# A change to a kernel

A Trainium2 kernel in raw Bass. Each change is traced through the code before it is run; then its result is given, and at the end why.

## The inputs

From the reference program:

~~~python
D_MODEL = 2048
BATCH = 1
SEQ = 256
DEPTH = 2
N_HEADS_MLA = 8
QK_NOPE_DIM = 128
QK_ROPE_DIM = 64
V_HEAD_DIM = 128
Q_LORA_RANK = 512
KV_LORA_RANK = 256
D_MLA = N_HEADS_MLA * V_HEAD_DIM
ROPE_THETA = 10000.0
Q_BLOCK = 128
POOL_WINDOWS = (2, 4, 8, 16)
N_POOL_GROUPS = 4
POOL_GROUP_DIM = 128
D_POOL = N_POOL_GROUPS * POOL_GROUP_DIM
N_CONV_HEADS = 4
CONV_HEAD_DIM = 128
D_CONV = N_CONV_HEADS * CONV_HEAD_DIM
CONV_WIDTH = 3
D_MIX = D_MLA + D_POOL + D_CONV
SPLIT_SIZES = (Q_LORA_RANK, KV_LORA_RANK, QK_ROPE_DIM, D_MLA, D_POOL, D_POOL, D_CONV, D_CONV, D_CONV, D_CONV)
D_IN_PROJ = sum(SPLIT_SIZES)
LN_EPS = 1e-5
RMS_EPS = 1e-6
DEEPNORM_ALPHA = (2 * DEPTH) ** 0.25
DEEPNORM_BETA = (8 * DEPTH) ** -0.25
DEPTH_2 = 1
HEAD_DIM = D_MODEL // 16
FOX_HEADS = 6
SWA_HEADS = 6
SWA_KV_HEADS = 2
MEM_HEADS = 4
MEM_LEN = 256
WINDOW = 128
D_FF = 5632
EPS = 1e-6
NEG_INF = -1e30
FOX_W = FOX_HEADS * HEAD_DIM
SWA_Q_W = SWA_HEADS * HEAD_DIM
MEM_W = MEM_HEADS * HEAD_DIM
def setup_inputs(seed=0):
    out = dict(first_inputs(seed))
    for name, value in second_inputs(seed + 1).items():
        if name != "x":
            out[name + "_2"] = value
    return out
def setup_inputs(seed=0):
    import zlib
    import numpy as np
    out = dict(_drawn_inputs(seed))
    spreads = {}
    factors = {'emb_ln_g': 4.604,
     'emb_ln_b': 4.037,
     'q_norm_g': 8.0,
     'kv_norm_g': 8.0,
     'pool_scale': 3.94,
     'b_out': 18.048,
     'ln_g': 3.582,
     'ln_b': 2.944,
     'ffn1_norm_2': 6.46,
     'mix_norm_2': 6.278,
     'mem_norm_2': 8.0,
     'fox_q_gain_2': 8.0,
     'fox_k_gain_2': 8.0,
     'swa_q_gain_2': 8.0,
     'swa_k_gain_2': 8.0,
     'swa_sinks_2': 31.352,
     'mem_q_gain_2': 8.0,
     'mem_k_gain_2': 8.0,
     'ffn2_norm_2': 7.394}
    for name, (base, spread) in spreads.items():
        noise = np.random.default_rng([zlib.crc32(name.encode()), seed]).standard_normal(out[name].shape)
        drawn = base * np.exp(spread * noise) if base else spread * noise
        out[name] = __import__('jax').numpy.asarray(drawn.astype(out[name].dtype))
    for name, factor in factors.items():
        out[name] = (out[name] * factor).astype(out[name].dtype)
    return out
~~~

## The kernel

This version passes the check below. Parts that the changes do not touch are left out, as marked.

~~~python
from contextlib import ExitStack
import numpy as np
import concourse.bass as bass
from concourse import mybir
F32 = mybir.dt.float32
F32R = mybir.dt.float32r
I32 = mybir.dt.int32
ALU = mybir.AluOpType
ACT = mybir.ActivationFunctionType
AX = mybir.AxisListType
P = 128
D = 2048
S = 256
KT = D // P
TB = S // P
DEPTH = 2
HEADS = 8
ROPE = 64
# ... lines 19 to 22 left out
FOX, SWA, SWA_KV, MEM = 6, 6, 2, 4
# ... lines 24 to 29 left out
QUAD = 32
# ... lines 31 to 35 left out
ALPHA = (2 * DEPTH) ** 0.25
MLA_SCALE = (128 + ROPE) ** -0.5
# ... lines 38 to 50 left out
for _name, _width in (
        ("emb_g", KT), ("emb_b", KT), ("ffn1_g", KT), ("mix_g", KT), ("mem_g", KT), ("ffn2_g", KT),
        ("ln_g", DEPTH * KT), ("ln_b", DEPTH * KT), ("b_out", DEPTH * KT),
        ("q_g", DEPTH * KQ), ("kv_g", DEPTH * KKV), ("pool_s", DEPTH * GROUPS), ("conv", DEPTH * 3 * GROUPS),
# ... lines 55 to 63 left out
def plan():
    regions = []
    for layer in range(DEPTH):
# ... lines 67 to 98 left out
        r.layer = int(r.name[-1]) if r.name[-1].isdigit() else 0
# ... lines 100 to 141 left out
    at = r.g0 + (s - r.s0) * r.groups
# ... lines 143 to 146 left out
N_OF = {n: i for i, n in enumerate(NORMS)}
# ... lines 148 to 164 left out
MLA_ALL = DEPTH * HEADS
# ... lines 166 to 168 left out
MIX_ORDER = [(2, 0, 1, 3)] * DEPTH + [(0, 1, 2, 3)]
def layer_steps(layer):
    steps = {}
    def put(slot, *step):
        for name, first in (("in_a", 0), ("uq", 16), ("uk", 20), ("uv", 21), ("in_b", 23), ("in_c", 31),
                            ("pool", 33), ("in_d", 34), ("out", 48)):
            r = REG[f"{name}{layer}"]
            if first <= slot < first + r.n:
                steps.setdefault((r.name, slot - first), []).append(step)
    if layer == 0:
        put(7, "tables")
        put(8, "clear_key")
        put(14, "memory_squares", 0)
        put(15, "memory_squares", 1)
        put(16, "memory_scale")
    put(8, "lat_square", layer)
    put(9, "lat_fold", layer)
    put(9, "lat_sum", layer)
    put(10, "lat_scale", layer)
# ... lines 188 to 195 stand in the diff
        head_steps(put, layer * HEADS + h, slot, slot + 4)
    for g in range(GROUPS):
        put(24 + 2 * g if g < 3 else 31, "pool", layer, g)
        put(25 + 2 * g, "silu", layer, 8 + g, 9 + g)
        put(33 + 4 * g, "silu", layer, 12 + g, 13 + g)
        put(34 + 4 * g, "conv", layer, g)
    for slot, c in zip((44, 45), MIX_ORDER[layer]):
        put(slot, "mix_split", layer, c)
    ln = f"ln{layer}"
    put(48 + 4, "shift", ln)
    put(48 + 5, "moments", ln, 0)
    put(48 + 8, "moments", ln, 1)
    put(48 + 12, "moments", ln, 2)
    for n in range(4):
# ... lines 210 to 214 left out
def mix_steps():
    steps = {}
    def put(slot, *step):
        where = (("nat0", slot) if slot < 8 else ("heads", slot - 8) if slot < 28 else ("nat1", slot - 28)
                 if slot < 32 else ("mixout", slot - 32))
        steps.setdefault(where, []).append(step)
# ... lines 221 to 229 left out
    for n, slot in enumerate((10, 11, 12, 13, 14, 15, 18, 19, 20, 21, 22, 23, 26, 27, 30, 30)):
        head_steps(put, MLA_ALL + n, slot, slot + 3 if n < FOX0 + 2 else 32)
    for slot, c in ((25, 0), (29, 1), (31, 2), (32, 3)):
        put(slot, "mix_split", DEPTH, c)
# ... lines 234 to 238 left out
def ffn_steps():
# ... lines 240 to 242 left out
    for n, step in enumerate((("memory_heads", 0), ("memory_heads", 1), ("memory_variance",), ("memory_root",),
# ... lines 244 to 248 left out
    def put(r, slot, *step):
        if slot >= r.n:
            r, slot = REGIONS[REGIONS.index(r) + 1], slot - r.n
        steps.setdefault((r.name, slot), []).append(step)
    for r in REGIONS:
        for e in range(r.n // WIDE if r.wide else 0):
# ... lines 255 to 257 left out
            for n, cut in enumerate(zip(moves, moves[1:])):
# ... lines 259 to 267 left out
for _l in range(DEPTH):
# ... lines 269 to 275 left out
for _l in range(DEPTH):
# ... lines 277 to 281 left out
def build(nc, t):
    with ExitStack() as ctx:
        cursor = [(nc.sbuf_base + 31) // 32 * 32]
        def at(name, shape, dt, offset=None):
            size = int(np.prod(shape[1:])) * 4
            if offset is None:
                offset = cursor[0]
                cursor[0] += (size + 31) // 32 * 32
            return nc.alloc_sbuf_tensor_at(name, shape, dt, offset=offset)
        raw = at("raw", [P, RAW, 16 * P], F32)
        high = at("high", [P, SPLIT, 16 * P], F32R)
        low = at("low", [P, SPLIT, 16 * P], F32R)
        xs = at("xs", [P, KT, 2 * S], F32R)
        x_at = cursor[0]
# ... lines 296 to 302 stand in the diff
        KB = 1024
        affine_ab = at("affine", [P, 4, 2 * S], F32, work)
        mem_tok = at("mem_tok", [P, TB, D], F32, work + 20 * KB)
        square = at("square", [P, KT, S], F32, work + 16 * KB)
        mixs = at("mixs", [P, KT, 2 * S], F32R, work)
        moment = at("moment", [P, 2 * S], F32, work + 32 * KB)
        moment_sq = at("moment_sq", [P, S], F32, work + 34 * KB)
        rows = at("rows", [P, 3, D], F32, work + 8 * KB)
        z = at("z", [P, TB, D], F32, work + 46 * KB)
        late_moment = at("late_moment", [P, 2 * S], F32, work + 46 * KB)
        wide_sq = at("wide_sq", [P, 2, WIDE_TILES, S], F32, work + 48 * KB)
        hidden = at("hidden", [P, CT, 2 * S], F32R, work)
        lat = at("lat", [P, 8, S], F32, work)
        v_mla = at("v_mla", [P, TB, HEADS * P], F32, work)
        lats = at("lats", [P, KQ + KKV, 2 * S], F32R, work + 8 * KB)
        pooled = at("pooled", [P, GROUPS, 2 * S], F32R, work + 8 * KB)
        rope_b = at("rope_b", [P, HEADS // 2, S], F32, work + 8 * KB)
        branch = at("branch", [P, 4, S], F32, work + 32 * KB)
        q = at("q", [P, 12, S], F32, work + 20 * KB)
# ... lines 322 to 328 stand in the diff
        decay = at("decay", [P, FOX, S], F32, work + 32 * KB)
        one_hot = at("one_hot", [P, FOX, P], F32, work + 38 * KB)
        cum_rows = at("cum_rows", [P, S], F32, work + 41 * KB)
        lowsum = at("lowsum", [P, 2, S], F32)
        memh_at = cursor[0]
        memh = at("memh", [P, KT // 2, 2 * S], F32R, memh_at)
        mem_b = at("mem_b", [P, KT // 2, 2 * S], F32, memh_at)
        wide_turn = at("wide_turn", [P, WIDE_TILES, S], F32, memh_at)
        key_high = at("key_high", [P, S], F32R)
        silu_g = at("silu_g", [P, S], F32)
        up = at("up", [P, S], F32)
        prod = at("prod", [P, S], F32)
        unit_at = cursor[0]
        unit_silu = at("unit_silu", [P, TB, S], F32, unit_at)
        unit_prod = at("unit_prod", [P, TB, S], F32, unit_at + 2 * KB)
        unit_turn = at("unit_turn", [P, 2, S], F32, unit_at + 4 * KB)
        wide_nat = at("wide_nat", [P, TB, 512], F32, unit_at + 6 * KB)
        prob = at("prob", [P, 2, TB, S], F32)
        turned = at("turned", [P, TURNED, TB, S], F32)
        assert cursor[0] == memh_at + 16 * KB
# ... lines 349 to 368 left out
        pos = at("pos", [P, S], I32, work + 38 * KB)
        ang = at("ang", [P, 5, S], F32, work + 39 * KB)
        assert cursor[0] <= nc.sbuf_usable_end, cursor[0] - nc.sbuf_usable_end
# ... lines 372 to 378 left out
        def sem(name):
            return ctx.enter_context(nc.semaphore(name))
# ... lines 381 to 391 left out
        mem_in = [sem(f"mem_in{n}") for n in range(DEPTH)]
# ... lines 393 to 402 left out
            sem(n) for n in ("shifted_by", "moments_in", "sumsq", "variance", "root"))
        split_h = sem("split_h")
        token_scale = sem("token_scale")
        split_l = sem("split_l")
        embedded = sem("embedded")
        unit_there, ln_scaled, z_second, z_pool = (sem(n) for n in ("unit_there", "ln_scaled", "z_second", "z_pool"))
        first_in = [sem(f"first_in{n}") for n in range(4)]
        angles, tables = sem("angles"), sem("tables")
        silu_done, hidden_done = sem("silu_done"), sem("hidden_done")
        unit_half, unit_turned, unit_high = sem("unit_half"), sem("unit_turned"), sem("unit_high")
        unit_scaled = sem("unit_scaled")
        wide_out, wide_turned, wide_added, wide_squared, wide_folded = (
            sem(n) for n in ("wide_out", "wide_turned", "wide_added", "wide_squared", "wide_folded"))
        lat_folded = sem("lat_folded")
# ... lines 417 to 423 stand in the diff
        scores_done, shifted, exps, probs, turns, turned_s, mixed, head_out = (
            sem(n) for n in ("scores_done", "shifted", "exps", "probs", "turns", "turned_s", "mixed", "head_out"))
        sink_exp = sem("sink_exp")
        pair_done = sem("pair_done")
        head_sq, head_var, head_root, head_normed, head_turned = (
            sem(n) for n in ("head_sq", "head_var", "head_root", "head_normed", "head_turned"))
        first_half = sem("first_half")
        logit_rows = sem("logit_rows")
        wf_split, logits, logit_in, soft_exp, soft_ln, logf, cum_sum, cum_done, decay_sum, decay_done = (
            sem(n) for n in ("wf_split", "logits", "logit_in", "soft_exp", "soft_ln", "logf", "cum_sum", "cum_done",
                             "decay_sum", "decay_done"))
        mix_final, mix_h, mix_l = sem("mix_final"), sem("mix_h"), sem("mix_l")
        def p_(name, i=0, n=1):
            o, w = AT[name]
# ... lines 438 to 444 left out
        def walk(eng, slot, between, chain=None):
# ... lines 446 to 544 left out
        def mix_split(name):
            return {"out0": 0, "out1": 1}.get(name)
# ... lines 547 to 607 left out
        def head_spec(n):
            if n < MLA_ALL:
                h = n % HEADS
                rope = (rope_first, rope_late)[h // 4][:, h % 4, :]
# ... lines 612 to 617 left out
            if m < FOX0:
                h = m - SWA0
                kv = h // (SWA // SWA_KV)
                return "swa", h, [(feat[:, MEM + SWA_KV + h, :], feat[:, MEM + kv, :])], [
                    v_nat[:, b, kv * P:(kv + 1) * P] for b in range(TB)], 4 + (h - 2) % SWA
            h = m - FOX0
            k_at = MEM + SWA_KV + SWA + 4 * (h // 2) + h % 2
# ... lines 625 to 665 left out
        def _(eng):
            cut = AT["upto"][0]
            for n in range(2 * TB):
                b, w = n // 2, slice(n % 2 * D // 2, (n % 2 + 1) * D // 2)
                eng.dma_start(x_tok[:, b, w], t["x"][:, b, w]).then_inc(x_in[n], 16)
            eng.dma_start(par[:, 0:cut], t["par"][:, 0:cut]).then_inc(par_in, 16)
            def slot(r, k, i):
# ... lines 673 to 676 left out
                if i is None and s < 2:
                    for n in range(2) if s == 0 else []:
                        for m in range(2):
                            w = slice(8 * P * n, 8 * P * (n + 1))
                            eng.dma_start(raw[:, m, w], t[r.array][m, :, w]).then_inc(first_in[2 * m + n], 16)
                else:
                    w = slice(0, sum(pieces_of(r, k)) * P)
                    eng.dma_start(raw[:, s % RAW, w], t[r.array][val(r.a0 + k, 4, i), :, w]).then_inc(loaded[s % RAW], 16)
                if r.name[:4] == "in_b" and k == 1:
                    eng.wait_ge(stored, REG[f"uk{r.layer}"].t0)
                    for a in range(0, P, ROPE // 2):
                        b = a ^ (ROPE // 2)
                        eng.dma_start(rope_b[a:a + ROPE // 2, :, :], q[b:b + ROPE // 2, HEADS:, :]).then_inc(swapped, 16)
                if r.name[:4] == "in_a" and k == 12:
                    eng.wait_ge(stored, r.t0 + 7)
                    for a in range(0, P, ROPE // 2):
                        b = a ^ (ROPE // 2)
                        eng.dma_start(lat[a:a + ROPE // 2, 7, :], lat[b:b + ROPE // 2, 6, :]).then_inc(kr_swapped, 16)
# ... lines 695 to 718 left out
        def _(eng):
# ... lines 720 to 739 left out
            def slot(r, k, i):
# ... lines 741 to 752 left out
                def bank_free(tile, per):
                    if r.name[:3] == "mem" and tile >= TB:
                        eng.wait_ge(turned_s, HEADS * (r.layer + 1))
# ... lines 756 to 784 left out
                if r.name in TOGETHER and k == 0:
# ... lines 786 to 791 left out
                    for b, n in order:
                        at_ = slice(b * P, (b + 1) * P)
                        if r.name == "in_a0" and n == 0 and b in (4, 8):
                            turn_chunk("emb", b // 4 + 1)
                        if r.name == "mixout":
# ... lines 797 to 799 left out
                            if b % 4 == 0 and n == 0:
                                eng.wait_ge(mix_l, 4 * DEPTH + b // 4 + 1)
# ... lines 802 to 819 left out
                elif r.kind == "unit":
# ... lines 821 to 829 left out
                    for piece in range(2):
                        piece_ready(piece)
                        for b in range(TB):
                            for c in range(per):
# ... lines 834 to 837 left out
                                w = slice(at_, at_ + 512)
# ... lines 839 to 868 left out
                elif r.kind == "down":
                    half = k % 2
                    eng.wait_ge(hidden_done, r.hidden0 + HALF * (half + 1))
                    a = bank_free(k // 2, 2) if not half else acc_of(r, r.t0 + k // 2)
                    if k == 4:
                        eng.wait_ge(wide_out, 2 * r.wide0)
                    for first, end in ((0, 8), (8, 11)) if k == 0 else ((b, b + 1) for b in range(HALF)):
                        for b in range(first, end):
                            if b in (0, r.pieces[0]):
                                piece_ready(int(b > 0))
                            product_high(a, hl(b)[0], hidden[:, HALF * half + b, :], half == 0 and b == 0)
                        for b in range(first, end):
                            last = product_low(a, hl(b)[1], hidden[:, HALF * half + b, :], half == 1 and b == HALF - 1)
# ... lines 882 to 905 left out
                elif r.kind == "uv":
                    piece_ready(0)
                    piece_ready(1)
                    for b in range(TB):
                        a = bank_free(TB * k + b, 0)
                        for c in range(KKV):
                            w = slice(column_of(r, c), column_of(r, c) + 512)
# ... lines 913 to 915 left out
                else:
                    group, q_ = natural_at(r, k)
                    for piece in range(2):
# ... lines 919 to 923 left out
                        for b in range(TB):
                            tile = TB * group + b
                            a = bank_free(tile, 0) if q_ == 0 and piece == 0 else bank_of(r, tile)
                            for c in range(2 * piece, 2 * piece + 2):
                                w = slice(c * 512, (c + 1) * 512)
# ... lines 929 to 952 left out
            def do(kind, *a):
# ... lines 954 to 959 left out
                elif kind == "memory_feature":
                    eng.wait_ge(mem_normed, TB)
                    for h in range(MEM):
# ... lines 963 to 966 left out
                elif kind == "feature":
                    c, half = a
                    if c == 0 and half == 0:
                        eng.wait_ge(variance, N_OF["mix"] + 1)
                    eng.wait_ge(head_normed, TB * (c + 1))
                    if c or half:
                        eng.wait_ge(pair_done, 2 + 2 * c + half)
                    for n in range(2):
                        for b in range(TB):
                            last = eng.transpose(sums[:, n * S + b * P:n * S + (b + 1) * P],
                                                 heads_in(b)[:, (2 * half + n) * P:(2 * half + n + 1) * P], ident)
# ... lines 978 to 1004 left out
                elif kind == "decay":
                    pair = a[0]
                    eng.wait_ge(cum_done, 1)
                    if pair:
                        eng.wait_ge(decay_done, pair)
                    for n in range(2):
                        last = eng.matmul(head_ps[1][:, n * S:(n + 1) * S], one_hot[0:FOX, 2 * pair + n, :], cum_rows[0:FOX, :],
                                          start=True, stop=True)
                    last.then_inc(decay_sum, 1)
                elif kind == "scores":
                    n = a[0]
                    what, h, qk, _, _ = head_spec(n)
                    if n >= 2:
                        eng.wait_ge(shifted, TB * (n - 1))
# ... lines 1019 to 1025 stand in the diff
                        eng.wait_ge(pair_done, 2 + p + 1)
                    for b in range(TB):
                        for m, (qc, kc) in enumerate(qk):
                            w = keys_seen(what, b)
                            last = eng.matmul(score[n % 2][:, b, 0:w], qc[:, b * P:(b + 1) * P], kc[:, 0:w],
                                              start=(m == 0), stop=(m == len(qk) - 1))
                    last.then_inc(scores_done, 1)
                elif kind == "turn":
                    n = a[0]
                    eng.wait_ge(probs, 2 * n + 2)
                    if n:
                        eng.wait_ge(turned_s, n)
                    for b, c in blocks_seen(head_spec(n)[0]):
                        last = eng.transpose(turn_ps[:, c, b * P:(b + 1) * P], prob[:, n % 2, b, c * P:(c + 1) * P], ident)
                    last.then_inc(turns, 1)
# ... lines 1041 to 1095 left out
        def _(eng):
            def split_high(piece, r, k, i):
# ... lines 1098 to 1104 left out
                to = column_of(r, piece)
                eng.activation(high[:, s % SPLIT, to:to + n * P],
                               raw[:, s % RAW, at_:at_ + n * P], ACT.Copy).then_inc((highs_a, highs_b)[piece], 1)
            def slot(r, k, i):
# ... lines 1109 to 1125 left out
                for nth, (tile, per, prod_, pper) in enumerate(done + [(None,) * 4]):
# ... lines 1127 to 1146 left out
                    eng.activation(lowsum_of(r, T), acc_of(r, T)[:, S:2 * S], ACT.Copy,
# ... lines 1148 to 1162 left out
            def hidden_high(r, k, i):
                eng.wait_ge(unit_turned, ups_till(r, k, i))
                eng.activation(hidden_pair(r, k, i)[:, :, 0:S], unit_turn[:, :, :], ACT.Copy).then_inc(unit_high, 1)
            def wide_copies(r, k, i):
# ... lines 1167 to 1169 left out
                for b in range(TB):
# ... lines 1171 to 1174 left out
                    eng.activation(wide_nat[:, b, :], unit_bank(r, k, b), ACT.Copy, scale=0.5).then_inc(wide_out, 1)
            def natural_out(r, k, tile, prod_):
# ... lines 1177 to 1191 left out
                eng.activation(natural_dest(r, tile)[:, 0:S], bank_of(r, tile)[:, 0:S], ACT.Copy, scale=scale)\
# ... lines 1193 to 1204 left out
            def moments(name, c):
                eng.wait_ge(shifted_by, LAYER_NORMS.index(name))
                for b in range(TB):
                    chunk_there(eng, name, c, b)
                    src = token_major(name)[:, b, 512 * c:512 * (c + 1)]
                    for m, func in enumerate((ACT.Identity, ACT.Square)):
# ... lines 1211 to 1213 left out
            def layer_norm(name, fill):
# ... lines 1215 to 1238 left out
                for j in range(KT // 2):
# ... lines 1240 to 1261 left out
                    if name == "ln1":
                        for kt in range(2 * j - 2, 2 * j + 2):
# ... lines 1264 to 1267 left out
                            eng.activation(xs[:, kt, 0:S], x[:, kt, :], ACT.Copy, scale=p_("ffn1_g", kt)).then_inc(split_h, 1)
                        continue
                    eng.wait_ge(embedded, KT // 2 * n + j + 1)
                    eng.activation(xs[:, 2 * j - 2:2 * j, 0:S], halves_of(affine[(j - 1) % 4]), ACT.Copy).then_inc(split_h, 2)
                    eng.wait_ge(embedded_v, KT // 2 * n + j + 1)
                    eng.activation(xs[:, 2 * j:2 * j + 2, 0:S], halves_of(affine[j % 4]), ACT.Copy).then_inc(split_h, 2)
# ... lines 1274 to 1283 left out
            def second_scaled(name, c):
                eng.wait_ge(ln_scaled, LAYER_NORMS.index(name) + 1)
                w = slice(512 * c, 512 * (c + 1))
                eng.activation(z[:, 1, w], token_major(name)[:, 1, w], ACT.Identity, bias=ln_bias[:, 1:2], scale=ln_inv[:, 1:2])\
                    .then_inc(z_second, 1)
            def whole_squares():
                for n in range(2 * TB):
                    b, w = n // 2, slice(n % 2 * D // 2, (n % 2 + 1) * D // 2)
# ... lines 1292 to 1295 left out
            def do(kind, *a):
                if kind == "factor":
                    take_root(a[0])
                elif kind == "shift":
                    name = a[0]
                    for b in range(TB):
                        chunk_there(eng, name, 0, b)
                        accumulate(accumulations(name, b), ACT.Copy, token_major(name)[:, b, 0:512], ln_first[:, b:b + 1])
                elif kind == "moments":
                    moments(*a)
                elif kind == "memory":
                    for n in range(*a):
                        src, to, gain, there = memory_tile(n)
                        eng.wait_ge(there, 16)
                        eng.activation(to[:, 0:S], src, ACT.Copy, scale=gain).then_inc(mem_h, 1)
# ... lines 1311 to 1320 left out
                elif kind == "memory_heads":
                    b = a[0]
                    eng.wait_ge(stored, REG["mem1"].t0 + 2 * TB)
                    for n in range(MEM):
# ... lines 1325 to 1329 left out
                elif kind == "memory_key":
                    eng.wait_ge(mem_turned, 1)
                    for half, bank_ in enumerate(head_ps):
                        eng.activation(memk[:, 2 * half:2 * half + 2, :], halves_of(bank_), ACT.Copy, scale=p_("mem_k"))\
# ... lines 1334 to 1338 left out
                elif kind == "gain":
# ... lines 1340 to 1342 left out
                        wait_added(eng, REG[source], kt)
                    else:
                        eng.wait_ge(stored, REG[source].t0 + kt + 1)
                    if kt == 0:
                        eng.wait_ge(products, REG[source].g0)
                    eng.activation(xs[:, kt, 0:S], x[:, kt, :], ACT.Copy, scale=p_(gain, kt)).then_inc(split_h, 1)
                elif kind == "wide_square":
                    e = a[0]
                    wait_added(eng, REG["wide11"], WIDE_TILES * e + 3)
                    if e > 1:
                        eng.wait_ge(wide_folded, e - 1)
                    eng.activation(wide_sq[:, e % 2, :, :], x[:, WIDE_TILES * e:WIDE_TILES * (e + 1), :], ACT.Square).then_inc(wide_squared, 1)
                elif kind == "lat_square":
                    eng.wait_ge(stored, REG[f"in_a{a[0]}"].t0 + KQ + KKV)
# ... lines 1357 to 1367 stand in the diff
                elif kind == "silu":
                    layer, lo, hi = a
                    eng.wait_ge(stored, gate_stored(layer, hi - 1))
                    eng.activation(mix[:, lo:hi, :], mix[:, lo:hi, :], ACT.Silu).then_inc(gated, 1)
                elif kind == "normed":
                    c = a[0]
                    if c:
                        eng.wait_ge(head_var, c)
                    for b in range(TB):
                        eng.wait_ge(stored, HEADS_T0 + TB * c + b + 1)
                        for n in range(4):
                            ins = eng.activation((scale_c[:, :], stage[:, 1, :])[b][:, n * P:(n + 1) * P], heads_in(b)[:, n * P:(n + 1) * P], ACT.Square,
                                                 accum_out=head_stat[:, 0, 4 * b + n:4 * b + n + 1])
                    ins.then_inc(head_sq, 1)
                    eng.wait_ge(head_var, c + 1)
                    eng.activation(head_stat[:, 2, :], head_stat[:, 1, :], ACT.Sqrt).then_inc(head_root, 1)
                elif kind == "feature":
                    c, half = a
                    pair, gain = pair_of(2 * c + half)
                    eng.wait_ge(head_turned, 2 * c + half + 1)
                    eng.activation(flat(pair), sums[:, :], ACT.Copy, scale=p_(gain)).then_inc(pair_done, 1)
# ... lines 1389 to 1405 left out
                elif kind == "turn":
# ... lines 1407 to 1411 left out
                    if head_spec(n)[0] == "mem":
                        eng.activation(flat(out_), flat(turn_ps[:, :, :]), ACT.Copy).then_inc(turned_s, 1)
                    else:
                        eng.activation(out_[:, 0, :], turn_ps[:, 0, :], ACT.Copy)
                        eng.activation(out_[:, 1, P:S], turn_ps[:, 1, P:S], ACT.Copy).then_inc(turned_s, 1)
                elif kind == "mix_split":
                    layer, c = a
                    at_ = MIX_ORDER[layer].index(c)
                    if layer == DEPTH:
                        eng.wait_ge(head_out, MLA_ALL + (MEM, FOX0, FOX0 + 2, FOX0 + FOX)[c])
                        eng.wait_ge(scores_done, MLA_ALL + (FOX0, FOX0 + 2, FOX0 + FOX, FOX0 + FOX)[c])
                    elif c == 2:
                        eng.wait_ge(stored, REG[f"in_d{layer}"].t0)
                        eng.wait_ge(scores_done, HEADS * (layer + 1))
# ... lines 1426 to 1428 left out
                    else:
                        eng.wait_ge(head_out, HEADS * (layer + 1))
                    eng.activation(mixs[:, 4 * c:4 * c + 4, 0:S], mix[:, 4 * c:4 * c + 4, :], ACT.Copy).then_inc(mix_h, 1)
# ... lines 1432 to 1442 left out
        def _(eng):
# ... lines 1444 to 1450 left out
            for c in range(2, 4):
                for b in range(TB):
                    w = slice(512 * c, 512 * (c + 1))
                    eng.tensor_scalar(z[:, b, w], x_tok[:, b, w], ln_offset[:, b:b + 1], ln_inv[:, b:b + 1], ALU.add, ALU.mult)\
                        .then_inc(z_pool, 1)
            eng.wait_ge(pos_in, 16)
            eng.wait_ge(par_in, 16)
            a0, a1, turns_, r, m = (ang[:, n, :] for n in range(5))
            step_(eng.tensor_copy(r, pos[:, :]))
            step_(eng.tensor_scalar(a0, r, p_("inv_freq"), None, ALU.mult))
            step_(eng.tensor_scalar(turns_, a0, INV_2PI, MAGIC, ALU.mult, ALU.add))
            step_(eng.tensor_scalar(turns_, turns_, -MAGIC, None, ALU.add))
            for part in (PI_A, PI_B, PI_C):
                step_(eng.tensor_scalar(m, turns_, -part, None, ALU.mult))
                step_(eng.tensor_tensor(a0, a0, m, ALU.add))
            step_(eng.tensor_scalar(a1, a0, float(np.pi / 2), None, ALU.add))
            step_(eng.tensor_scalar(m, a1, PI_IN, -2 * float(np.pi), ALU.is_gt, ALU.mult))
            step_(eng.tensor_tensor(a1, a1, m, ALU.add))
# ... lines 1469 to 1474 stand in the diff
            step_ = chain.step
            def split_low(piece, r, k, i):
                s = r.s0 + k
                n, at_ = pieces_of(r, k)[piece], piece * pieces_of(r, k)[0] * P
                w = slice(column_of(r, piece), column_of(r, piece) + n * P)
                eng.wait_ge((highs_a, highs_b)[piece], val(s + 1, 4, i))
                eng.tensor_tensor(low[:, s % SPLIT, w], raw[:, s % RAW, at_:at_ + n * P], high[:, s % SPLIT, w].bitcast(F32),
                                  ALU.subtract).then_inc((lows_a, lows_b)[piece], 1)
            def slot(r, k, i):
                if r.name in FILL:
                    if k == 0:
                        layer_norm(FILL[r.name], r)
                    return
                nxt = following(r, k, i)
# ... lines 1489 to 1498 left out
                for nth, (tile, per, prod_, pper) in enumerate(done):
# ... lines 1500 to 1514 left out
            def hidden_turn(r, k, i):
# ... lines 1516 to 1519 left out
                to = unit_turn[:, :, :].rearrange("p m (b q s) -> p q b m s", b=TB, s=QUAD)
                for n in (2 * part, 2 * part + 1):
                    for j in range(P // QUAD):
                        ins = eng.transpose(to[QUAD * j:QUAD * (j + 1), n, :, :, :], from_[QUAD * n:QUAD * (n + 1), j, :, :, :])
                if part:
                    ins.then_inc(unit_turned, 1)
            def hidden_low(r, k, i):
                eng.wait_ge(unit_high, ups_till(r, k, i))
                pair = hidden_pair(r, k, i)
                eng.tensor_tensor(pair[:, :, S:2 * S], unit_turn[:, :, :], pair[:, :, 0:S].bitcast(F32), ALU.subtract)\
                    .then_inc(hidden_done, 2)
            def store(r, k, i, tile, per):
# ... lines 1532 to 1548 left out
                if r.name[:3] == "out":
                    b, w = tile % TB, slice(512 * (tile // TB), 512 * (tile // TB + 1))
                    done(eng.tensor_tensor(z[:, b, w], acc[T % 2][:, :], x_tok[:, b, w], ALU.add))
                elif r.kind in ("natural", "uv"):
# ... lines 1553 to 1561 left out
                    to, from_ = natural_dest(r, tile)[:, S:2 * S], bank_of(r, tile)[:, S:2 * S]
                    if r.name[:3] == "nat" or r.name == "heads":
                        done(eng.tensor_scalar(to, from_, token[:, 2, b:b + 1], None, ALU.mult))
                    elif r.name == "mem0" and tile < TB:
                        done(eng.tensor_scalar(to, from_, mem_inv[:, 8 + b:9 + b], None, ALU.mult))
                    else:
                        done(eng.tensor_copy(to, from_))
# ... lines 1569 to 1609 left out
            def variance_of(name):
                c = N_OF[name]
                if name == "emb":
# ... lines 1613 to 1624 left out
                    eng.tensor_tensor(ln_var, ln_var, ln_square, ALU.subtract).then_inc(variance, 1)
# ... lines 1626 to 1629 left out
                if name in LAYER_NORMS:
# ... lines 1631 to 1634 left out
                    eng.tensor_tensor(ln_offset, ln_shift, ln_mean, ALU.subtract)
                    step_(eng.tensor_tensor(ln_square, ln_mean, ln_mean, ALU.mult))
                    eng.tensor_tensor(ln_var, ln_var, ln_square, ALU.subtract).then_inc(variance, 1)
# ... lines 1638 to 1642 left out
                to = token if name == "mix" else unit_stat
                eng.tensor_scalar(to[:, 0, :], sums[:, 0:TB], 1.0 / D, RMS_EPS, ALU.mult, ALU.add).then_inc(variance, 1)
                eng.wait_ge(root, c + 1)
            def split_low_of(name, kt, gain):
                eng.wait_ge(split_h, split_count(name, kt))
                eng.scalar_tensor_tensor(out=xs[:, kt, S:2 * S], in0=x[:, kt, :], scalar=p_(gain, kt),
                                         in1=xs[:, kt, 0:S].bitcast(F32), op0=ALU.mult, op1=ALU.subtract).then_inc(split_l, 1)
            def rotate(a, b, c, s_, out, out_b, count):
                step_(eng.tensor_tensor(out, a, c, ALU.mult))
                step_(eng.tensor_tensor(out_b, b, s_, ALU.mult))
                eng.tensor_tensor(out, out, out_b, ALU.add).then_inc(roped, 1)
                eng.wait_ge(roped, count)
            def do(kind, *a):
# ... lines 1656 to 1660 left out
                elif kind == "memory":
                    for n in range(*a):
                        src, to, gain, _ = memory_tile(n)
                        eng.wait_ge(mem_h, n + 1)
                        eng.scalar_tensor_tensor(out=to[:, S:2 * S], in0=src, scalar=gain, in1=to[:, 0:S].bitcast(F32),
                                                 op0=ALU.mult, op1=ALU.subtract).then_inc(mem_l, 1)
# ... lines 1667 to 1675 left out
                elif kind == "fold":
                    half = square[:, 0:2, :]
                    step_(eng.tensor_tensor(half, half, square[:, 2:4, :], ALU.add))
                    added("ffn1", eng.tensor_tensor(moment[:, S:2 * S], square[:, 0, :], square[:, 1, :], ALU.add), True)
                elif kind == "memory_variance":
                    eng.wait_ge(accumulated, accumulations("memory_heads", 8))
                    for b in range(TB):
                        w = slice(4 * b, 4 * b + 4)
# ... lines 1684 to 1697 left out
                elif kind == "residual":
                    layer, c = a
                    w = slice(512 * c, 512 * (c + 1))
# ... lines 1701 to 1721 left out
                elif kind == "wide_move":
# ... lines 1723 to 1725 left out
                    to = wide_turn[:, :, :].rearrange("p m (b q s) -> p q b m s", b=TB, s=QUAD)
                    for n, j in [divmod(at_, P // QUAD) for at_ in range(first, end)]:
                        ins = eng.transpose(to[QUAD * j:QUAD * (j + 1), n, :, :, :], from_[QUAD * n:QUAD * (n + 1), j, :, :, :])
# ... lines 1729 to 1767 left out
                elif kind == "lat_split":
                    n = KQ + KKV
                    step_(eng.tensor_copy(lats[:, :, 0:S], lat[:, 0:n, :]))
                    eng.tensor_tensor(lats[:, :, S:2 * S], lat[:, 0:n, :], lats[:, :, 0:S].bitcast(F32), ALU.subtract)\
                        .then_inc(lat_ready, 1)
                elif kind == "clear_key":
                    for half in range(2):
                        a_ = slice(ROPE * (1 - half), ROPE * (1 - half) + ROPE)
                        ins = eng.memset(key_low[a_, half, :].bitcast(F32), 0.0)
                    step_(ins)
                elif kind == "rope_k":
                    layer = a[0]
                    eng.wait_ge(tables, 1)
                    eng.wait_ge(kr_swapped, 64 * (layer + 1))
                    step_(eng.tensor_tensor(lat[:, 6, :], lat[:, 6, :], cos[:, :], ALU.mult))
                    step_(eng.tensor_tensor(lat[:, 7, :], lat[:, 7, :], sin[:, :], ALU.mult))
                    step_(eng.tensor_tensor(lat[:, 6, :], lat[:, 6, :], lat[:, 7, :], ALU.add))
                    step_(eng.tensor_copy(key_high[:, :], lat[:, 6, :]))
                    for half in range(2):
                        a = slice(ROPE * half, ROPE * half + ROPE)
                        ins = eng.tensor_tensor(key_low[a, half, :], lat[a, 6, :], key_high[a, :].bitcast(F32), ALU.subtract)
                    ins.then_inc(roped, 1)
                    eng.wait_ge(roped, 2 * layer + 1)
                elif kind == "rope_q":
                    layer = a[0]
                    wide = [v[:, :].unsqueeze(1).to_broadcast([P, HEADS // 2, S]) for v in (cos, sin)]
# ... lines 1794 to 1804 stand in the diff
                    def tap(w):
                        return p_("conv", (3 * layer + w) * GROUPS + g)
                    eng.wait_ge(stored, conv_tile(layer, 4 * g + 2) + 1)
                    u, y = silu_g[:, :], scale_c[:, 0:S]
                    step_(eng.tensor_tensor(u, branch[:, 0, :], branch[:, 1, :], ALU.mult))
                    step_(eng.tensor_scalar(y, u, tap(2), None, ALU.mult))
                    for back in (1, 2):
                        step_(eng.scalar_tensor_tensor(out=y[:, back:S], in0=u[:, 0:S - back], scalar=tap(2 - back),
                                                       in1=y[:, back:S], op0=ALU.mult, op1=ALU.add))
                    eng.wait_ge(gated, gates_done(layer, 12 + g))
                    step_(eng.tensor_tensor(mix[:, 12 + g, :], mix[:, 12 + g, :], y, ALU.mult))
                elif kind == "pool":
                    layer, g = a
                    w = WINDOWS[g]
# ... lines 1819 to 1828 left out
                    step_(eng.scalar_tensor_tensor(out=y[:, w:S], in0=cur[:, w:S], scalar=1.0 / w, in1=src[:, w:S],
                                                   op0=ALU.mult, op1=ALU.subtract))
                    step_(eng.tensor_tensor(y[:, 0:w], cur[:, 0:w], p_("count", 0, w), ALU.mult))
                    step_(eng.tensor_tensor(y[:, 0:w], y[:, 0:w], src[:, 0:w], ALU.subtract))
                    step_(eng.tensor_copy(pooled[:, g, 0:S], y))
                    eng.tensor_tensor(pooled[:, g, S:2 * S], y, pooled[:, g, 0:S].bitcast(F32), ALU.subtract)\
# ... lines 1835 to 1847 left out
                elif kind == "forget":
                    eng.wait_ge(logits, 1)
                    both = slice(0, 2 * FOX)
                    step_(eng.tensor_copy(prod[both, :], head_ps[1][both, S:2 * S]))
                    eng.tensor_tensor(up[both, :], head_ps[1][both, 0:S], prod[both, :], ALU.add).then_inc(logit_rows, 1)
                elif kind == "forget_turn":
# ... lines 1854 to 1862 left out
                    eng.scalar_tensor_tensor(out=fz[:, 0, :, :], in0=fz[:, 0, :, :], scalar=0.0, in1=fz[:, 3, :, :],
                                             op0=ALU.min, op1=ALU.subtract).then_inc(logf, 1)
# ... lines 1865 to 1876 left out
                elif kind == "mix_split":
                    layer, c = a
                    eng.wait_ge(mix_h, 4 * layer + MIX_ORDER[layer].index(c) + 1)
                    w = slice(4 * c, 4 * c + 4)
                    eng.tensor_tensor(mixs[:, w, S:2 * S], mix[:, w, :], mixs[:, w, 0:S].bitcast(F32), ALU.subtract)\
                        .then_inc(mix_l, 1)
                elif kind == "mixv":
# ... lines 1884 to 1886 left out
                    if what == "mla":
                        eng.wait_ge(gated, gates_done(n // HEADS, dest))
# ... lines 1889 to 1892 left out
            def shifted_scores(n):
# ... lines 1894 to 1900 left out
                if what == "fox":
                    eng.wait_ge(decay_done, FOX // 2)
                    for b in range(TB):
                        w = keys_seen(what, b)
                        ins = eng.scalar_tensor_tensor(out=pr[:, b, 0:w], in0=sc[:, b, 0:w], scalar=cum[:, b, h:h + 1],
                                                       in1=decay[:, h, 0:w], op0=ALU.add, op1=ALU.subtract)
                    step_(ins)
                slope = float(np.float32(2.0 ** (-8.0 * (h + 1) / SWA)))
                for b in range(TB):
                    w = keys_seen(what, b)
                    to, from_ = pr[:, b, 0:w], sc[:, b, 0:w]
                    if what == "mla":
                        ins = eng.scalar_tensor_tensor(out=to, in0=from_, scalar=MLA_SCALE, in1=causal[:, b, 0:w],
                                                       op0=ALU.mult, op1=ALU.add)
                    elif what == "mem":
                        ins = eng.tensor_copy(to, from_)
                    elif what == "fox":
                        ins = eng.tensor_tensor(to, to, causal[:, b, 0:w], ALU.add)
                    else:
                        ins = eng.scalar_tensor_tensor(out=to, in0=dist[:, b, 0:w], scalar=-slope, in1=from_,
# ... lines 1921 to 1942 left out
            def z_chunk(name, c):
                w = slice(512 * c, 512 * (c + 1))
# ... lines 1945 to 1959 left out
            def lows_of(name, j):
# ... lines 1961 to 1978 left out
                for i in (j - 1, j):
                    eng.wait_ge(split_h, split_count(name, 2 * i + 1))
                    w = slice(2 * i, 2 * i + 2)
                    eng.tensor_tensor(xs[:, w, S:2 * S], halves_of(affine[i % 4]), xs[:, w, 0:S].bitcast(F32), ALU.subtract)\
# ... lines 1983 to 2008 left out
                    elif j == 6:
                        split_low(0, r, 0, None)
                    lows_of(name, j)
                if name != "emb":
                    split_low(1, r, 0, None)
                    for tile in range(TB, 2 * TB):
                        store(fill, 3, None, tile, 0)
                    split_low(1, r, 1, None)
                if name == "ln1":
                    eng.wait_ge(squared, 1)
                    for q4 in range(1, 4):
                        eng.wait_ge(squared, q4 + 1)
                        step_(eng.tensor_tensor(square[:, 0:4, :], square[:, 0:4, :], square[:, 4 * q4:4 * q4 + 4, :], ALU.add))
            def between(name):
# ... lines 2023 to 2029 stand in the diff
                    eng.wait_ge(wf_in, 16)
                    wf_in_k = wf[:, :].rearrange("p (k f) -> p k f", k=KT)
                    step_(eng.tensor_copy(wfs[:, :, 0:FOX], wf_in_k))
                    eng.tensor_tensor(wfs[:, :, FOX:2 * FOX], wf_in_k, wfs[:, :, 0:FOX].bitcast(F32),
                                      ALU.subtract).then_inc(wf_split, 1)
                if mix_split(name) is not None:
                    n = mix_split(name)
                    for c in MIX_ORDER[n][2:]:
                        do("mix_split", n, c)
                for n in norms_before(name):
                    split_low_of(n, KT - 1, GAIN_OF[n][0])
                if name in ("wide11", "mixout"):
                    step_(eng.memset((late_moment if name == "wide11" else moment)[:, :], 0.0))
            walk(eng, slot, between, chain)
# ... lines 2044 to 2048 left out
        self.eng, self.sem, self.n, self.i, self.per = eng, sem, 0, None, 0
# ... lines 2050 to 2070 left out
def layout(inp):
# ... lines 2072 to 2074 left out
    starts = dict(zip(("q", "kv", "kr", "g", "p", "gp", "ch", "cb", "cc", "gc"),
                      np.cumsum([0, QLAT, KVLAT, ROPE, 1024, 512, 512, 512, 512, 512])))
    half = ROPE // 2
    first = [arange(QLAT + KVLAT), starts["kr"] + arange(P) % ROPE, starts["g"] + arange(1024)]
# ... lines 2079 to 2081 left out
    out["w_in"] = np.concatenate([_tiles(a["w_in"][l], columns) for l in range(DEPTH)])
    per = P + ROPE
    nope = (arange(HEADS)[:, None] * per + arange(P)).ravel()
    rope = [(h + HEADS // 2 * (arange(P) // ROPE)) * per + P + arange(P) % ROPE for h in range(HEADS // 2)]
    uq = [_tiles(a["w_uq"][l], np.concatenate([nope] + rope)) for l in range(DEPTH)]
    out["w_uq"] = np.concatenate([u.reshape(4, 3, P, QLAT).transpose(0, 2, 1, 3).reshape(4, P, 3 * QLAT) for u in uq])
    kcols = (arange(HEADS)[:, None] * 2 * P + arange(P)).ravel()
    out["w_uk"] = np.stack([_tiles(a["w_ukv"][l], kcols).transpose(1, 0, 2).reshape(P, -1) for l in range(DEPTH)])
    out["w_uv"] = np.concatenate([_rows(a["w_ukv"][l][:, kcols + P], KKV, 512) for l in range(DEPTH)])
    out["w_pool"] = np.ascontiguousarray(a["w_pool"].transpose(0, 2, 1, 3)).reshape(DEPTH, P, GROUPS * P)
    chunks = [a["w_out"][l].reshape(4, 512, D)[list(MIX_ORDER[l])].reshape(D, D) for l in range(DEPTH)]
    out["w_out"] = np.concatenate([_rows(w, 4, 512) for w in chunks])
    rows = [(a["emb_ln_g"], a["emb_ln_b"], a["b_out"][0]), (a["ln_g"][0], a["ln_b"][0], a["b_out"][1])]
    out["rows"] = np.ascontiguousarray(np.broadcast_to(np.asarray(rows)[:, None], (DEPTH, P, 3, D)))
# ... lines 2096 to 2117 left out
    cuts = np.cumsum([0, FOX * P, FOX * P, FOX * P, FOX, SWA * P, SWA_KV * P, SWA_KV * P, MEM * P])
# ... lines 2119 to 2128 left out
    order = list(range(FOX + SWA, FOX + SWA + MEM)) + [FOX + (2 + h) % SWA for h in range(SWA)] + list(range(FOX))
    out["w_mixout"] = _tiles(a["w_out_2"][0].reshape(KT, P, D)[order].reshape(D, D))
    mk, mv = (_rows(a[f"w_mem_{n}_2"][0], 4, 512).reshape(DEPTH, 2, P, D) for n in "kv")
# ... lines 2132 to 2142 left out
    inv_freq = np.float32(10000.0) ** (-(arange(P) % half).astype(np.float32) / np.float32(half))
    values = dict(
# ... lines 2145 to 2152 left out
        rope_sign=np.where(arange(P) % ROPE < half, -1, 1).astype(np.float32).reshape(P, 1), inv_freq=inv_freq.reshape(P, 1).astype(np.float32),
# ... lines 2154 to 2169 left out
~~~

## The check

Each version is built for the chip and then run in the instruction-level simulator with its race detector on. The run must end, and the outputs must be finite and agree with the reference within bounds. A version can fail by a data race, a semaphore race, a deadlock, NaN or inf, wrong values, a read of memory that it has not written, or a refusal by the build. The simulator fills memory that was never written with NaN and refuses most reads of bytes that still belong to an earlier tile.

## Change 1, to the kernel above

~~~diff
--- before.py
+++ after.py
@@ -188,8 +188,9 @@
     put(11, "lat_gain", layer)
     put(12, "lat_split", layer)
     put(13, "rope_k", layer)
-    put(23, "rope_q", layer)
-    put(24, "rope_split", layer)
+    put(21, "rope_q", layer)
+    put(22, "rope_split", layer, 0)
+    put(24, "rope_split", layer, 1)
     put(13, "silu", layer, 0, 4)
     put(24, "silu", layer, 4, 8)
     for h, slot in enumerate((24, 26, 28, 30, 34, 36, 38, 40)):
@@ -296,7 +297,7 @@
         x = at("x", [P, KT, S], F32)
         x_tok = at("x_tok", [P, TB, D], F32, x_at)
         memk = at("memk", [P, MEM, S], F32)
-        rope_late = at("rope_late", [P, HEADS // 2, S], F32R, cursor[0] - 4 * S * MEM)
+        rope_first = at("rope_first", [P, HEADS // 2, S], F32R, cursor[0] - 4 * S * MEM)
         memv = at("memv", [P, TB, MEM * P], F32)
         work = cursor[0]
         cursor[0] += 63488
@@ -322,7 +323,7 @@
         lat_sq = at("lat_sq", [P, 6, S], F32, work + 24 * KB)
         kn = at("kn", [P, HEADS, S], F32, work + 36 * KB)
         key_low = at("key_low", [P, 2, S], F32R, work + 44 * KB)
-        rope_first = at("rope_first", [P, HEADS // 2, S], F32R, work + 16 * KB)
+        rope_late = at("rope_late", [P, HEADS // 2, S], F32R, work + 16 * KB)
         mix = at("mix", [P, KT, S], F32, work + 46 * KB)
         feat = at("feat", [P, 24, S], F32, work)
         v_nat = at("v_nat", [P, TB, (FOX + SWA_KV) * P], F32, work + 24 * KB)
@@ -417,7 +418,7 @@
         lat_sq_done, lat_sums, lat_var, lat_root, lat_ready = (
             sem(n) for n in ("lat_sq_done", "lat_sums", "lat_var", "lat_root", "lat_ready"))
         swapped, kr_swapped = sem("swapped"), sem("kr_swapped")
-        roped, rope_high, rope_low = sem("roped"), sem("rope_high"), sem("rope_low")
+        roped, rope_high, rope_low, rope_pool = sem("roped"), sem("rope_high"), sem("rope_low"), sem("rope_pool")
         gated = sem("gated")
         pool_ready = sem("pool_ready")
         negmax = sem("negmax")
@@ -1019,7 +1020,7 @@
                     if what == "mla":
                         layer = n // HEADS
                         eng.wait_ge(stored, REG[f"in_b{layer}"].t0)
-                        eng.wait_ge(rope_low, 2 * layer + 2)
+                        eng.wait_ge((rope_low, rope_pool)[h // 4], layer + 1)
                     else:
                         eng.wait_ge(stored, HEADS_T0)
                         p = {"mem": h // 2, "swa": 3 + h // 2, "fox": 7 + 2 * (h // 2)}[what]
@@ -1357,11 +1358,11 @@
                     eng.wait_ge(residual_done, a[0] + 1)
                     eng.activation(lat_sq[:, :, :], lat[:, 0:KQ + KKV, :], ACT.Square).then_inc(lat_sq_done, 1)
                 elif kind == "rope_split":
-                    layer = a[0]
+                    layer, half = a
                     eng.wait_ge(roped, 2 * layer + 2)
-                    for half, to in enumerate((rope_first, rope_late)):
-                        a_ = slice(ROPE * half, ROPE * half + ROPE)
-                        eng.activation(to[a_, :, :], q[a_, HEADS:, :], ACT.Copy).then_inc(rope_high, 1)
+                    to = (rope_first, rope_late)[half]
+                    a_ = slice(ROPE * half, ROPE * half + ROPE)
+                    eng.activation(to[a_, :, :], q[a_, HEADS:, :], ACT.Copy).then_inc(rope_high, 1)
                 elif kind == "lat_scale":
                     eng.wait_ge(lat_var, a[0] + 1)
                     eng.activation(scale_b[:, :], scale_a[:, :], ACT.Sqrt).then_inc(lat_root, 1)
@@ -1469,6 +1470,10 @@
             step_(eng.tensor_scalar(a0, a0, PI_IN, -PI_IN, ALU.min, ALU.max))
             step_(eng.tensor_scalar(a0, a0, p_("rope_sign"), None, ALU.mult))
             eng.tensor_scalar(a1, a1, PI_IN, -PI_IN, ALU.min, ALU.max).then_inc(angles, 1)
+            for layer in range(DEPTH):
+                eng.wait_ge(rope_high, 2 * layer + 2)
+                eng.tensor_tensor(rope_late[0:ROPE, :, :], q[ROPE:, HEADS:, :], rope_late[ROPE:, :, :].bitcast(F32), ALU.subtract)\
+                    .then_inc(rope_pool, 1)
         @block.vector
         def _(eng):
             chain = Chain(eng, dve_order)
@@ -1794,11 +1799,10 @@
                     eng.wait_ge(swapped, 64 * (layer + 1))
                     rotate(q[:, HEADS:, :], rope_b[:, :, :], *wide, q[:, HEADS:, :], rope_b[:, :, :], 2 * layer + 2)
                 elif kind == "rope_split":
-                    layer = a[0]
-                    for half, to in enumerate((rope_first, rope_late)):
-                        a_, other = (slice(ROPE * n, ROPE * n + ROPE) for n in (half, 1 - half))
-                        eng.wait_ge(rope_high, 2 * layer + half + 1)
-                        eng.tensor_tensor(to[other, :, :], q[a_, HEADS:, :], to[a_, :, :].bitcast(F32), ALU.subtract)\
+                    layer, half = a
+                    if half == 0:
+                        eng.wait_ge(rope_high, 2 * layer + 1)
+                        eng.tensor_tensor(rope_first[ROPE:, :, :], q[0:ROPE, HEADS:, :], rope_first[0:ROPE, :, :].bitcast(F32), ALU.subtract)\
                             .then_inc(rope_low, 1)
                 elif kind == "conv":
                     layer, g = a
@@ -2023,7 +2027,7 @@
                 if name == "in_a0":
                     eng.memset(unit[:, :], 1.0).then_inc(unit_there, 1)
                     layer_norm("emb", None)
-                if name == "in_b0":
+                if name == "out1":
                     for g in ("fox_q", "swa_q", "mem_q"):
                         step_(eng.tensor_scalar(p_(g), p_(g), HEAD_SCALE, None, ALU.mult))
                     step_(eng.tensor_scalar(neg_sink[:, :], p_("sinks", 0, SWA), -1.0, None, ALU.mult))
~~~

### Trace

1. The diff, hunk by hunk.
- Schedule: `rope_q` moves from slot 23 to 21. `rope_split` at 24 becomes half 0 at 22 and half 1 at 24.
- Addresses: `rope_first` takes the 4 KiB under `memk`; `rope_late` takes `work + 16 KB`.
- Semaphores: `rope_pool` is added.
- TensorE `scores`: the wait `rope_low >= 2*layer+2` becomes `rope_low` or `rope_pool` `>= layer+1`, chosen by `h // 4`.
- ScalarE `rope_split`: one half per call.
- The block that ends with `angles` (it makes the `z_pool` increments): a loop over layers computes the low part of `rope_late` and increments `rope_pool`.
- VectorE `rope_split`: only half 0 does work.
- `between`: the gain scaling, `neg_sink` and the `wf` split below it run at `out1` instead of `in_b0`.

2. Byte map, relative to `work`. `lat` is 0–8 KB and `lats` is 6·512·4 = 12 KB at 8–20. Its tiles 0–3 are 8–16 and tiles 4–5 are 16–20. `rope_b` is 8–12, `pooled` 8–16, `q` 20–32 with its rope tiles at 28–32, `kn` 36–44, `key_low` 44–46. `rope_late` is now 16–20. `rope_first` is 4·256·4 = 4096 bytes, exactly `memk`. The cursor does not move, so space is unchanged.

3. Does half 0 at slot 22 overwrite something still in use? The uv slots are 21 and 22, and they contract over `KKV` tiles, the `lats` tail at 16–20 KB. Half 0 writes `rope_first`, which no longer lies there. Half 1, which does write 16–20, stays at slot 24. ScalarE's uv copy-out precedes that slot in its own stream, and half 1 keeps its former position and bytes. The name swap is therefore what makes the early half safe. Within `memk`, the earlier user is the previous layer's heads, whose scores ended before that layer's `mix_split` (`scores_done, HEADS * (layer + 1)`).

4. Can `rope_q` at slot 21 obtain its swap? It waits `swapped, 64 * (layer + 1)`: four DMAs of 16 per layer, issued by the loader at `in_b` k == 1, slot 24, after `stored >= uk.t0`. The uq tiles come from slots 16–19, three each, so 12 tiles should be stored around VectorE's slot 20. The loader must also pass its wait for a free raw buffer for slot 24. With three buffers that concerns the split of slot 21, made one slot ahead during slot 20. With two buffers it concerns slot 22, whose split is in VectorE's `slot` for 21.

5. The value of `RAW` and the body of `walk` are left out. `slot` takes `nxt = following(r, k, i)` near its start. The printed lines show no cycle: the DMA needs neither a later `rope_split` nor a later product. This remains a risk, not a finding.

6. Does the swap DMA overwrite `lats` under the uv reads? It writes `rope_b`, 8–12 KB, which are q-latent tiles. These are read by uq, and `stored >= uk.t0` follows their products. The kv tiles at 16–20 are untouched. The rotate then writes `q[:, HEADS:, :]` and `rope_b` only after `swapped` has its full count, so all DMA reads of `q` have landed. Closed.

7. Counts on `roped` and `rope_high`. `rope_k` brings `roped` to 2l+1 and `rotate` to 2l+2. ScalarE half 0 waits 2l+2: 2 for layer 0, 4 for layer 1. It brings `rope_high` to 2l+1, which VectorE awaits in the same slot 22. Half 1 brings it to 2l+2, which the pool loop awaits: 2, then 4. ScalarE is the only incrementer, in FIFO order, and 2l+2 needs both copies complete. VectorE slot 21 does not need ScalarE slot 22, so there is no cycle.

8. The TensorE waits. `rope_low` now rises once per layer: 1, then 2. For h = 0–3, `layer + 1` covers the half 0 low, which itself follows the high of half 0. For h = 4–7, `rope_pool` reaches 1, then 2, after `rope_high >= 2l+2`. `key_high` and `key_low` were written by `rope_k` at slot 13, and TensorE is ordered behind them by `rope_low` at h = 0, since VectorE waits `roped, 2*layer+1` before going on. Heads 4–7 come later in the same stream. Closed.

9. Values. The rope column map puts head h in partitions 0–63 and head h+4 in 64–127. Half 1 high goes to `rope_late[64:128]`, and its low is `q[64:128] - high` into `rope_late[0:64]`. This is the removed formula with `half == 1`. `head_spec` picks `(rope_first, rope_late)[h // 4]` by name, so the swapped addresses do not exchange heads. All 128 partitions of both tensors are written.

10. Legality of the new pool instruction. All operands are SBUF, so the PSUM ban does not apply. Both inputs start at partition 64, the output at 0, and each spans 64. `tensor_tensor` is an operation that engine runs. The Trainium skill's GPSIMD page warns that consecutive Pool instructions do not order its cores, but the bytes read here come from ScalarE and VectorE behind a semaphore. That page says each core works on its native 16 partitions and does not address an output starting elsewhere than the inputs; nothing printed refuses it. The two inputs share a quadrant.

11. Who may overwrite the pool engine's operands? `mixs` covers 0–32 KB, and chunk 2 (16–24) overlaps `rope_late`, now read until head 7. The ScalarE branch `c == 2` waits `scores_done, HEADS * (layer + 1)`, all eight heads. Chunk 3 (24–32) overlaps the rope part of `q`. It comes last in `MIX_ORDER`, after chunk 2, and the scores of heads 4–7 already waited `rope_pool`, so the pool read is complete by then. VectorE's low half waits `mix_h`. `pooled` stops at 16 KB. Closed, and layer 1 repeats it with 16.

12. Does the pool stream stall anyone? Its loop follows `angles`, the last increment before it, so tables at slot 7 do not wait for it. Nothing printed comes after the loop. Layer 1's pass needs only layer 1's `rope_high`.

13. The move to `out1`. `fox_q`, `swa_q` and `mem_q` gains are used by `feature` steps after `head_turned`, in the later mixer, and `neg_sink` by its sliding heads. The forget logits also belong to that mixer. VectorE reaches `out1` before it. The placement of `wf` and `wfs`, and the other users of `wf_split`, are left out; the printed lines show no consumer before `out1`.

14. Weighing. No printed line gives a fault. The riskiest new access is the pool write of `rope_late` at 16–20 KB, between the uv reads and the mixer split. It is opened by `rope_high, 2 * layer + 2` and closed by `scores_done, HEADS * (layer + 1)`. The residual doubt is the unseen raw-buffer wait at slot 21 (a deadlock if it fails) and the unseen home of `wf`. A pass is the forecast.

Verdict before the run: it passes the check (chance of passing: 80 in 100).

### Result

The version passed the check. It also gave the right result on a Trainium2 chip.

## Why change 1 passed

A near version failed with a data race:

~~~text
RaceCondition: Single-core race (core 0)
WRITE(rope_first_79) without proper synchronization with prior op READ(lats_71) which is PE instruction #693, but this WRITE is only synchronized with PE instructions through #690.
Prior Instruction I-2350 :  PE Matmult out=[dt.float32@score0_set:[[512, 128], [1, 512]]] in=[dt.float32r@low_51_set+1024:[[4096, 128], [1, 512]], dt.float32r@lats_71_set+2048:[[3072, 128], [1, 128]]] start_tensor_calc=False stop_tensor_calc=False tile_size=(128, 128) tile_position=(0, 0) 
[cut]
~~~

From that version to this one:

~~~diff
--- before.py
+++ after.py
@@ -191,5 +191,5 @@
     put(21, "rope_q", layer)
     put(22, "rope_split", layer, 0)
-    put(22, "rope_split", layer, 1)
+    put(24, "rope_split", layer, 1)
     put(13, "silu", layer, 0, 4)
     put(24, "silu", layer, 4, 8)
@@ -298,5 +298,5 @@
         x_tok = at("x_tok", [P, TB, D], F32, x_at)
         memk = at("memk", [P, MEM, S], F32)
-        rope_late = at("rope_late", [P, HEADS // 2, S], F32R, cursor[0] - 4 * S * MEM)
+        rope_first = at("rope_first", [P, HEADS // 2, S], F32R, cursor[0] - 4 * S * MEM)
         memv = at("memv", [P, TB, MEM * P], F32)
         work = cursor[0]
@@ -324,5 +324,5 @@
         kn = at("kn", [P, HEADS, S], F32, work + 36 * KB)
         key_low = at("key_low", [P, 2, S], F32R, work + 44 * KB)
-        rope_first = at("rope_first", [P, HEADS // 2, S], F32R, work + 16 * KB)
+        rope_late = at("rope_late", [P, HEADS // 2, S], F32R, work + 16 * KB)
         mix = at("mix", [P, KT, S], F32, work + 46 * KB)
         feat = at("feat", [P, 24, S], F32, work)
~~~

The tightest place is `work + 16 KB`. `lats` starts at `work + 8 KB` and each tile takes 2 KB, so kv tiles 4 and 5 fill 16–20 KB. The `uv` matmuls read them in slots 21 and 22. The change moves half 0 of the split to slot 22, and two edits keep this safe. `rope_first = at("rope_first", [P, HEADS // 2, S], F32R, cursor[0] - 4 * S * MEM)` sends the early half to the `memk` bytes. `put(24, "rope_split", layer, 1)` keeps the writer of 16–20 KB after `uv`.

The near version had `rope_first` at `work + 16 * KB` and still split half 0 at slot 22. Its message names WRITE(rope_first) against a matmult read of `lats_71_set+2048`. In elements, 2048 / 512 = tile 4, or 8 KB into `lats`, which is exactly `work + 16 KB`. PE was synchronised only through #690, while the read is #693. The writer's engine is not printed; likely it is the ScalarE copy of half 0, because `roped` orders it after the rotation and not after the last `uv` products. In the kernel before the change, both halves ran at slot 24.

The deciding rule, from code and message, is that a write over aliased bytes must be ordered after the last matmul that reads them.

The trace in hindsight. The forecast was right, and step 3 decided it: the `uv` slots are 21 and 22, and "The name swap is therefore what makes the early half safe". That is the near version's race, found beforehand. One clause of step 3 is false: half 1 does not keep its former bytes. It keeps slot 24, but `rope_late` moves from the `memk` bytes to `work + 16 KB`, the bytes that half 0 wrote at slot 24 before. The conclusion holds, because those bytes still have their writer at slot 24.

Step 3 also says ScalarE's `uv` copy-out precedes slot 24; its waits stand partly in left-out lines. Steps 4 and 5 left the raw-buffer wait open, and step 13 left open the placement of `wf` and the users of `wf_split`. The simulator pass settles both there. Step 10's doubt about a Pool output at partition 0 with inputs at 64 is settled by the correct chip result: the cores count from each operand's start, so the shift is served.

To carry over. When a step moves to an earlier slot, list every buffer that shares bytes with its output and check that the last matmul reading those bytes is waited for before the new slot; the semaphore for the step's own inputs may not cover it.
